# First-tile batching of the matmuls in the shared linear routine, and regrouping of the final output stores

A Trainium2 kernel in Tile, reviewed for correctness before it was run.

## The reference

~~~python
import math
import jax, jax.numpy as jnp
from jax import lax
import numpy as np
D_MODEL = 2048
BATCH = 1
SEQ = 256
DEPTH = 2
GRID_W = 64
CTX_LEN = 256
N_MLA_HEADS = 8
Q_RANK = 512
KV_RANK = 256
QK_NOPE = 128
QK_ROPE = 64
V_HEAD = 128
QK_HEAD = QK_NOPE + QK_ROPE
ATTN_SCALE = QK_HEAD ** -0.5
MLA_IN = Q_RANK + KV_RANK + QK_ROPE
MLA_OUT = N_MLA_HEADS * V_HEAD
Q_BLOCK = 128
ROPE_AXIS = QK_ROPE // 2
ROPE_FREQS = ROPE_AXIS // 2
ROPE_THETA = 10000.0
POOL_WIDTH = D_MODEL // 2
POOL_WINDOWS = (2, 4, 8, 16)
POOL_GROUPS = len(POOL_WINDOWS)
POOL_GROUP = POOL_WIDTH // POOL_GROUPS
IN_WIDTH = MLA_IN + POOL_WIDTH
EVEN_MIX_WIDTH = MLA_OUT + POOL_WIDTH
FOURIER_GROUPS = 4
FOURIER_GROUP = D_MODEL // FOURIER_GROUPS
D_FF = 4 * D_MODEL
EPS = 1e-6
N_EVEN = (DEPTH + 1) // 2
N_ODD = DEPTH // 2
kernel_name = 'hybrid_mla_pool_fourier_dit'
def rmsnorm(x, g):
    xf = x.astype(jnp.float32)
    y = xf * lax.rsqrt(jnp.mean(xf * xf, axis=-1, keepdims=True) + EPS)
    return (y * g.astype(jnp.float32)).astype(x.dtype)
def modulate(h, shift, scale):
    return h * (1 + scale) + shift
def axial_rope_tables(n):
    rows = n // GRID_W
    r = jnp.broadcast_to(jnp.arange(rows, dtype=jnp.float32)[:, None], (rows, GRID_W)).reshape(n)
    col = jnp.broadcast_to(jnp.arange(GRID_W, dtype=jnp.float32)[None, :], (rows, GRID_W)).reshape(n)
    inv = ROPE_THETA ** (-2.0 * jnp.arange(ROPE_FREQS, dtype=jnp.float32) / ROPE_AXIS)
    ang = jnp.stack([r[:, None] * inv, col[:, None] * inv], axis=1)
    ang = jnp.broadcast_to(ang[:, :, None, :], (n, 2, 2, ROPE_FREQS)).reshape(n, QK_ROPE)
    return jnp.cos(ang), jnp.sin(ang)
def rotate_half_axial(x):
    xr = x.reshape(x.shape[:-1] + (2, 2, ROPE_FREQS))
    return jnp.concatenate([-xr[..., 1:, :], xr[..., :1, :]], axis=-2).reshape(x.shape)
def apply_rope(x, cos, sin):
    return x * cos + rotate_half_axial(x) * sin
def mla_queries(p, q_norm, w_uq):
    b, n, _ = p.shape
    q = (rmsnorm(p[..., :Q_RANK], q_norm) @ w_uq).reshape(b, n, N_MLA_HEADS, QK_HEAD)
    return q[..., :QK_NOPE], q[..., QK_NOPE:]
def mla_keys(p, kv_norm, w_ukv):
    b, n, _ = p.shape
    kv_lat = p[..., Q_RANK:Q_RANK + KV_RANK]
    k_rope = p[..., Q_RANK + KV_RANK:MLA_IN]
    kv = (rmsnorm(kv_lat, kv_norm) @ w_ukv).reshape(b, n, N_MLA_HEADS, QK_NOPE + V_HEAD)
    return kv[..., :QK_NOPE], k_rope, kv[..., QK_NOPE:]
def attend(qn, qr, kn, kr, v):
    s = jnp.einsum('bqhd,bkhd->bhqk', qn, kn) + jnp.einsum('bqhr,bkr->bhqk', qr, kr)
    p = jax.nn.softmax(s.astype(jnp.float32) * ATTN_SCALE, axis=-1).astype(v.dtype)
    return jnp.einsum('bhqk,bkhd->bqhd', p, v)
def latent_attention(qn, qr, kn, kr, v):
    b, n, h, _ = qn.shape
    nb = n // Q_BLOCK
    def to_blocks(t):
        return jnp.moveaxis(t.reshape((b, nb, Q_BLOCK) + t.shape[2:]), 1, 0)
    out = lax.map(lambda qs: attend(qs[0], qs[1], kn, kr, v), (to_blocks(qn), to_blocks(qr)))
    return jnp.moveaxis(out, 0, 1).reshape(b, n, h * V_HEAD)
def multiscale_pool(u, w_pool, pool_scale):
    b, n, _ = u.shape
    ug = u.reshape(b, n, POOL_GROUPS, POOL_GROUP).astype(jnp.float32)
    cs = jnp.concatenate([jnp.zeros((b, 1, POOL_GROUPS, POOL_GROUP), jnp.float32),
                          jnp.cumsum(ug, axis=1)], axis=1)
    t = jnp.arange(n)
    means = []
    for gi, w in enumerate(POOL_WINDOWS):
        lo = jnp.clip(t - w // 2, 0, n)
        hi = jnp.clip(t + w // 2, 0, n)
        cg = cs[:, :, gi]
        means.append((cg[:, hi] - cg[:, lo]) / (hi - lo).astype(jnp.float32)[None, :, None])
    pooled = (jnp.stack(means, axis=2) - ug).astype(u.dtype)
    y = jnp.einsum('bngc,gcd->bngd', pooled, w_pool)
    return y.reshape(b, n, POOL_WIDTH) * pool_scale
def even_mixer(hx, hc, w_in, q_norm, w_uq, kv_norm, w_ukv, w_pool, pool_scale, w_out, cos, sin, ctx_out):
    px = hx @ w_in
    pc = hc @ w_in
    qn, qr = mla_queries(px, q_norm, w_uq)
    kn, kr, v = mla_keys(px, kv_norm, w_ukv)
    ckn, ckr, cv = mla_keys(pc, kv_norm, w_ukv)
    qr = apply_rope(qr, cos[:, None, :], sin[:, None, :])
    kr = apply_rope(kr, cos, sin)
    kn_all = jnp.concatenate([ckn, kn], axis=1)
    kr_all = jnp.concatenate([ckr, kr], axis=1)
    v_all = jnp.concatenate([cv, v], axis=1)
    attn_x = latent_attention(qn, qr, kn_all, kr_all, v_all)
    pool_x = multiscale_pool(px[..., MLA_IN:], w_pool, pool_scale)
    yx = jnp.concatenate([attn_x, pool_x], axis=-1) @ w_out
    if not ctx_out:
        return yx, None
    b, l, _ = hc.shape
    cqn, cqr = mla_queries(pc, q_norm, w_uq)
    attn_c = attend(cqn, cqr, ckn, ckr, cv).reshape(b, l, MLA_OUT)
    pool_c = multiscale_pool(pc[..., MLA_IN:], w_pool, pool_scale)
    yc = jnp.concatenate([attn_c, pool_c], axis=-1) @ w_out
    return yx, yc
def fourier_mixer(h, w_out):
    b, n, _ = h.shape
    hg = h.astype(jnp.float32).reshape(b, n, FOURIER_GROUPS, FOURIER_GROUP)
    f = jnp.fft.fftn(hg, axes=(1, 3), norm='ortho').real
    return f.reshape(b, n, D_MODEL).astype(h.dtype) @ w_out
def sq_relu_mlp(h, w1, w2):
    return jnp.square(jax.nn.relu(h @ w1)) @ w2
def setup_inputs(seed: int = 0) -> dict:
    key = jax.random.key(seed)
    ks = jax.random.split(key, 20)
    def nrm(k, shape, scale):
        return jax.random.normal(k, shape, jnp.float32) * scale
    return {
        'x': nrm(ks[0], (BATCH, SEQ, D_MODEL), 1.0),
        'c': nrm(ks[1], (BATCH, D_MODEL), 1.0),
        'ctx': nrm(ks[2], (BATCH, CTX_LEN, D_MODEL), 1.0),
        'c_ctx': nrm(ks[3], (D_MODEL,), 1.0),
        'w_mod': nrm(ks[4], (DEPTH, D_MODEL, 6 * D_MODEL), 0.5 * D_MODEL ** -0.5),
        'b_mod': nrm(ks[5], (DEPTH, 6 * D_MODEL), 0.02),
        'norm1': 1.0 + nrm(ks[6], (DEPTH, D_MODEL), 0.05),
        'norm2': 1.0 + nrm(ks[7], (DEPTH, D_MODEL), 0.05),
        'w_in': nrm(ks[8], (N_EVEN, D_MODEL, IN_WIDTH), D_MODEL ** -0.5),
        'q_norm': 1.0 + nrm(ks[9], (N_EVEN, Q_RANK), 0.05),
        'w_uq': nrm(ks[10], (N_EVEN, Q_RANK, N_MLA_HEADS * QK_HEAD), Q_RANK ** -0.5),
        'kv_norm': 1.0 + nrm(ks[11], (N_EVEN, KV_RANK), 0.05),
        'w_ukv': nrm(ks[12], (N_EVEN, KV_RANK, N_MLA_HEADS * (QK_NOPE + V_HEAD)), KV_RANK ** -0.5),
        'w_pool': nrm(ks[13], (N_EVEN, POOL_GROUPS, POOL_GROUP, POOL_GROUP), POOL_GROUP ** -0.5),
        'pool_scale': 1.0 + nrm(ks[14], (N_EVEN, POOL_WIDTH), 0.1),
        'w_out_even': nrm(ks[15], (N_EVEN, EVEN_MIX_WIDTH, D_MODEL), EVEN_MIX_WIDTH ** -0.5),
        'w_out_odd': nrm(ks[16], (N_ODD, D_MODEL, D_MODEL), D_MODEL ** -0.5),
        'w_mlp1': nrm(ks[17], (DEPTH, D_MODEL, D_FF), D_MODEL ** -0.5),
        'w_mlp2': nrm(ks[18], (DEPTH, D_FF, D_MODEL), D_FF ** -0.5),
        'final_norm': 1.0 + nrm(ks[19], (D_MODEL,), 0.05),
    }
def reference(x, c, ctx, c_ctx, w_mod, b_mod, norm1, norm2, w_in, q_norm, w_uq, kv_norm, w_ukv,
              w_pool, pool_scale, w_out_even, w_out_odd, w_mlp1, w_mlp2, final_norm):
    n = x.shape[1]
    cos, sin = axial_rope_tables(n)
    cos = cos.astype(x.dtype)
    sin = sin.astype(x.dtype)
    for l in range(DEPTH):
        last = l == DEPTH - 1
        even = l % 2 == 0
        i = l // 2
        mod_x = (jax.nn.silu(c) @ w_mod[l] + b_mod[l])[:, None, :]
        sh1, sc1, g1, sh2, sc2, g2 = jnp.split(mod_x, 6, axis=-1)
        hx = modulate(rmsnorm(x, norm1[l]), sh1, sc1)
        need_ctx = (not last) or even
        if need_ctx:
            mod_c = jax.nn.silu(c_ctx) @ w_mod[l] + b_mod[l]
            csh1, csc1, cg1, csh2, csc2, cg2 = jnp.split(mod_c, 6, axis=-1)
            hc = modulate(rmsnorm(ctx, norm1[l]), csh1, csc1)
        if even:
            yx, yc = even_mixer(hx, hc, w_in[i], q_norm[i], w_uq[i], kv_norm[i], w_ukv[i],
                                w_pool[i], pool_scale[i], w_out_even[i], cos, sin, not last)
        else:
            yx = fourier_mixer(hx, w_out_odd[i])
            yc = None if last else fourier_mixer(hc, w_out_odd[i])
        x = x + g1 * yx
        x = x + g2 * sq_relu_mlp(modulate(rmsnorm(x, norm2[l]), sh2, sc2), w_mlp1[l], w_mlp2[l])
        if not last:
            ctx = ctx + cg1 * yc
            ctx = ctx + cg2 * sq_relu_mlp(modulate(rmsnorm(ctx, norm2[l]), csh2, csc2),
                                          w_mlp1[l], w_mlp2[l])
    return rmsnorm(x, final_norm)
_drawn_inputs = setup_inputs
def setup_inputs(seed=0):
    import zlib
    import numpy as np
    out = dict(_drawn_inputs(seed))
    spreads = {}
    factors = {'ctx': 5.174,
     'norm1': 3.855,
     'q_norm': 8.0,
     'w_uq': 2.997,
     'kv_norm': 8.0,
     'pool_scale': 2.755,
     'norm2': 4.68}
    for name, (base, spread) in spreads.items():
        noise = np.random.default_rng([zlib.crc32(name.encode()), seed]).standard_normal(out[name].shape)
        drawn = base * np.exp(spread * noise) if base else spread * noise
        out[name] = __import__('jax').numpy.asarray(drawn.astype(out[name].dtype))
    for name, factor in factors.items():
        out[name] = (out[name] * factor).astype(out[name].dtype)
    return out
~~~

## The kernel before

This version passed the check below.

~~~python
import math
from contextlib import ExitStack
import numpy as np
import concourse.bass as bass
import concourse.tile as tile
from concourse import mybir
from concourse._compat import with_exitstack
F32 = mybir.dt.float32
F32R = mybir.dt.float32r
AF = mybir.ActivationFunctionType
ALU = mybir.AluOpType
AX = mybir.AxisListType
P = 128
T = 256
D = 2048
NB = D // P
DFF = 8192
NH = 8
NP = NH // 2
QR = 512
KVR = 256
EPS = 1e-6
FIRST = T / math.sqrt(T * 512)
SCALE = 192 ** -0.5
WINDOWS = (2, 4, 8, 16)
LATE = 2
V_N1 = (0, 16)
V_N2 = (32, 48)
V_FN = 64
V_QN = 80
V_KN = 84
V_PS = 86
V_BM = (94, 190)
V_END = 286
@with_exitstack
def hybrid_dit(ctx: ExitStack, tc: tile.TileContext, xT, ctxT, c2, cb_in, vecs, wmod_s, wmod0, wmod1,
               w_kq, w_pl, w_uq, w_ukv, w_pool, w_oe, w_oo, w1, w2,
               rope, band, ident_in, sel_in, dftc, dftn, out):
    nc = tc.nc
    ctx.enter_context(tc.manual_schedule(engines={mybir.EngineType.SP, mybir.EngineType.PE}))
    cp = ctx.enter_context(tc.tile_pool(name="cp", bufs=1))
    wp = ctx.enter_context(tc.tile_pool(name="wp", bufs=6))
    hp = ctx.enter_context(tc.tile_pool(name="hp", bufs=6))
    ap = ctx.enter_context(tc.tile_pool(name="ap", bufs=36))
    sp = ctx.enter_context(tc.tile_pool(name="sp", bufs=8))
    sq = ctx.enter_context(tc.tile_pool(name="sq", bufs=2))
    tp = ctx.enter_context(tc.tile_pool(name="tp", bufs=4))
    pp = ctx.enter_context(tc.tile_pool(name="pp", bufs=8, space=bass.MemoryType.PSUM))
    def unit(name="u"):
        return ap.tile([P, 512], F32R, name=name, tag="a")
    def funit(name="fu"):
        return ap.tile([P, 512], F32, name=name, tag="a")
    def scr(name="s"):
        return sp.tile([P, T], F32, name=name, tag="s")
    def stat(name):
        return sq.tile([P, T], F32, name=name, tag="st")
    def bank(name="mm"):
        return pp.tile([P, 512], F32, name=name, tag="mm")
    def tiny(n, name="t"):
        return tp.tile([P, 16], F32, name=name, tag=name)[:, :n]
    def half(b, i):
        return b[:, i * T:(i + 1) * T]
    def mm(o, l, r, start, stop):
        nc.tensor.matmul(o, l, r, start=start, stop=stop, skip_group_check=True)
    todo, late = [], []
    pace = [0.0, 0.0]
    whole = set()
    def mod_vector(l, which, norm=None):
        src = wmod0[which - 2] if l == 0 else wmod1[which]
        for j in range(NB):
            todo.append((l, which, norm, j, src[j]))
    def mod_step():
        l, which, norm, j, src = todo.pop(0)
        w = wp.tile([P, 2048], F32, name="W", tag="W")
        nc.sync.dma_start(w, src)
        late.append((w, l, which, norm, j))
    def mod_sums():
        while late:
            w, l, which, norm, j = late.pop(0)
            nc.vector.scalar_tensor_tensor(w, w, 1.0, cb, ALU.mult, ALU.mult,
                                           accum_out=mods[l][:, which, j:j + 1])
            if j == NB - 1:
                whole.add((l, which))
                v = mods[l][:, which]
                b = V_BM[l] + which * NB
                nc.vector.tensor_tensor(v, v, vec[:, b:b + NB], ALU.add)
                if norm is not None:
                    scales(mods[l], which, norm)
    def mod_rest():
        while todo:
            mod_step()
            mod_sums()
        mod_sums()
        pace[1] = 0.0
    def load(src, n=2048):
        mod_sums()
        w = wp.tile([P, 2048], F32, name="W", tag="W")
        nc.sync.dma_start(w[:, :n], src)
        pace[1] += pace[0]
        while pace[1] >= 1 and todo:
            pace[1] -= 1
            mod_step()
        return w
    def split(w, lo, n, nn):
        h = hp.tile([P, 1024], F32R, name="H", tag="H")
        l = hp.tile([P, 1024], F32R, name="L", tag="L")
        nc.scalar.copy(h[:, :n], w[:, lo:lo + n])
        nc.vector.tensor_tensor(l[:, :n], w[:, lo:lo + n], h.bitcast(F32)[:, :n], ALU.subtract)
        return [(h[:, i:i + nn], l[:, i:i + nn]) for i in range(0, n, nn)]
    def split_act(u, src, n=T):
        nc.scalar.copy(u[:, :n], src)
        nc.vector.tensor_tensor(u[:, n:2 * n], src, u.bitcast(F32)[:, :n], ALU.subtract)
    def split_pair(h, l, src):
        nc.scalar.copy(h, src)
        nc.vector.tensor_tensor(l, src, h.bitcast(F32), ALU.subtract)
    def wide(ps, wts, j, acts, first, last):
        js = slice(j * P, (j + 1) * P)
        n = len(wts)
        for k, (h, l) in enumerate(wts):
            mm(ps, h[:, js], acts[k], first and k == 0, False)
            mm(ps[:, T:], l[:, js], acts[k][:, :T], False, last and k == n - 1)
    def wides(outs, wts, acts, first, last, done):
        n = len(wts)
        for j, ps in enumerate(outs):
            for k, (h, _) in enumerate(wts):
                mm(ps, h[:, j * P:(j + 1) * P], acts[k], first and k == 0, False)
        for j, ps in enumerate(outs):
            for k, (_, l) in enumerate(wts):
                mm(ps[:, T:], l[:, j * P:(j + 1) * P], acts[k][:, :T], False, last and k == n - 1)
            if last:
                done(j)
    def narrow(o, wts, j, acts, first, last):
        js = slice(j * P, (j + 1) * P)
        n = len(wts)
        for k, (h, l) in enumerate(wts):
            mm(o, h[:, js], acts[k][:, :T], first and k == 0, False)
            mm(o, h[:, js], acts[k][:, T:], False, False)
            mm(o, l[:, js], acts[k][:, :T], False, last and k == n - 1)
    def plain(o, wts, j, acts, first, last):
        js = slice(j * P, (j + 1) * P)
        n = len(wts)
        for k, w in enumerate(wts):
            mm(o, w[:, js], acts[k], first and k == 0, last and k == n - 1)
    def linear(tiles, acts, evac, nb=4, slim=False, drain=False):
        own = slim and drain
        if own:
            ps = [half(bank(), 0) for _ in range(nb)]
        elif slim:
            banks = [bank() for _ in range(nb // 2)]
            ps = [half(banks[j // 2], j % 2) for j in range(nb)]
        else:
            ps = [bank() for _ in range(nb)]
        for i, (srcs, k0) in enumerate(tiles):
            for s, src in enumerate(srcs):
                w = load(src)
                final = i == len(tiles) - 1
                for k in (0, 2):
                    wts = split(w, k * 512, 1024, 512)
                    first, last = i == 0 and k == 0, final and k == 2
                    part = acts[k0 + k:k0 + k + 2]
                    whole_tile = not slim and i > 0 and not (drain and final)
                    if whole_tile and k == 0:
                        held = wts
                        yield
                        continue
                    if whole_tile:
                        wts, part = held + wts, acts[k0:k0 + 4]
                    if drain and final:
                        if k == 0:
                            held = wts
                            yield
                            continue
                        wts, part = held + wts, acts[k0:k0 + 4]
                    elif not slim:
                        wides(ps[4 * s:4 * s + 4], wts, part, first, last,
                              lambda j: evac(4 * s + j, ps[4 * s + j]))
                        yield
                        continue
                    for j in range(4):
                        o = ps[4 * s + j]
                        if slim:
                            narrow(o, wts, j, part, first and (own or j % 2 == 0), last and (own or j % 2 == 1))
                        else:
                            wide(o, wts, j, part, first, last)
                        if last and (own or not slim):
                            evac(4 * s + j, o)
                        elif last and j % 2:
                            evac(4 * s + j - 1, ps[4 * s + j - 1])
                            evac(4 * s + j, o)
                    yield
    def run(steps):
        for _ in steps:
            pass
    def weave(main, filler):
        for n in main:
            for _ in range(n):
                next(filler, None)
        run(filler)
    def sumsq(acc, src, first):
        if first:
            nc.scalar.square(acc, src)
        else:
            q = scr("q")
            nc.scalar.square(q, src)
            nc.vector.tensor_tensor(acc, acc, q, ALU.add)
    def token_sums(ps, src, n, first, last, nb=2):
        for b in range(nb):
            mm(ps[:, b:b + 1], src[:, b * P:(b + 1) * P], ones[n], first and b == 0, last and b == nb - 1)
    def rstd(ps, nb=2, first=False):
        v, s, r, a = (tiny(4, m)[:, :nb] for m in ("va", "sd", "rr", "nw"))
        if first:
            nc.scalar.activation(s, ps[:, :nb], AF.Sqrt, bias=eps)
        nc.vector.tensor_scalar(v, ps[:, :nb], EPS, None, ALU.add)
        if not first:
            nc.scalar.activation(s, v, AF.Sqrt)
        nc.vector.reciprocal(r, s)
        nc.vector.tensor_tensor(a, r, r, ALU.mult)
        nc.vector.scalar_tensor_tensor(a, a, -0.5, v, ALU.mult, ALU.mult)
        nc.vector.scalar_tensor_tensor(r, a, 1.5, r, ALU.add, ALU.mult)
        return r
    def awake(acts, n):
        if n:
            o = bank("wk")
            for i in range(n):
                mm(o, acts[i][:, :P], acts[i], i == 0, i == n - 1)
    def rstd_of(parts, acts=(), n=0):
        ps = bank("var")
        for i, a in enumerate(parts):
            if i == 1:
                awake(acts, n)
            token_sums(ps, a, D, i == 0, i == len(parts) - 1)
        return rstd(ps, 2, len(parts) > 1)
    def spread(r, nb=2):
        o = bank("rb")
        for b in range(nb):
            d = scr("dg")[:, :P]
            nc.vector.tensor_scalar(d, ident, r[:, b:b + 1], None, ALU.mult)
            mm(o[:, b * P:(b + 1) * P], one, d, True, True)
        return o[:, :nb * P]
    def modulated(src, r, scol, bcol):
        u = unit("h")
        t = scr("xr")
        nc.vector.scalar_tensor_tensor(t, src, scol, r, ALU.mult, ALU.mult)
        nc.scalar.activation(u[:, :T], t, AF.Identity, bias=bcol)
        nc.vector.scalar_tensor_tensor(u[:, T:], t, bcol, u.bitcast(F32)[:, :T], ALU.add, ALU.subtract)
        return u
    def scales(m, which, norm, lo=0, n=NB):
        v = m[:, which, lo:lo + n]
        nc.vector.scalar_tensor_tensor(v, v, 1.0, vec[:, norm + lo:norm + lo + n], ALU.add, ALU.mult)
    def renorm(acc, l, wsc, wsh, acts):
        assert (l, wsc) in whole and (l, wsh) in whole
        r = rstd_of(acc, acts, 5)
        awake(acts, 6)
        r = spread(r)
        awake(acts, 8)
        return [modulated(x[:, i], r, mods[l][:, wsc, i:i + 1], mods[l][:, wsh, i:i + 1]) for i in range(NB)]
    c2s = cp.tile([P, 32], F32, name="c2s")
    nc.sync.dma_start(c2s, c2)
    one = cp.tile([P, P], F32, name="one")
    nc.gpsimd.memset(one, 1.0)
    own = cp.tile([P, 2], F32, name="own")
    nc.gpsimd.memset(own, 0.0)
    nc.gpsimd.memset(own[:64, 0:1], 1.0)
    nc.gpsimd.memset(own[64:, 1:2], 1.0)
    eps = cp.tile([P, 1], F32, name="eps")
    nc.gpsimd.memset(eps, EPS)
    ones = {}
    for n in (D, QR, KVR):
        ones[n] = cp.tile([P, 1], F32, name=f"ones{n}")
        nc.gpsimd.memset(ones[n], 1.0 / n)
    vec = cp.tile([P, V_END], F32, name="vec")
    ident = cp.tile([P, P], F32, name="ident")
    sel = cp.tile([P, 2], F32, name="sel")
    cb = cp.tile([P, D], F32, name="cb")
    x = cp.tile([P, NB, T], F32, name="x")
    mods = [cp.tile([P, 6, NB], F32, name=f"mods{l}") for l in range(2)]
    cmod = cp.tile([P, 2, NB], F32, name="cmod")
    def column(i):
        return vec[:, i:i + 1]
    csil = cp.tile([P, 2, NB], F32, name="csil")
    nc.scalar.activation(csil.rearrange("p a b -> p (a b)"), c2s, AF.Silu)
    cstf = funit("cstf").rearrange("p (k s) -> p k s", s=32)
    nc.gpsimd.memset(cstf, 0.0)
    nc.vector.tensor_copy(cstf[:, :, 0], csil[:, 0])
    nc.vector.tensor_copy(cstf[:, :, 1], csil[:, 1])
    def start_tile(row, g, which, kh):
        w = load(wmod_s[which * 8 + g, kh])
        o = half(row, 1 - which)
        for kb in range(8):
            j = 32 * (kb % 4)
            mm(o[j:j + 32], cstf[:, 8 * kh + kb, :], w[:, kb * T:(kb + 1) * T],
               which == 1 and kh == 0 and kb < 4, which == 0 and kh == 1 and kb > 3)
    def start_columns(row, g):
        rs = funit("rows")
        nc.scalar.copy(rs, row)
        tr = bank("mtr")
        for which in (1, 0):
            for j in range(2):
                i = 2 * which + j
                lo = (1 - which) * T + j * P
                mm(tr[:, 2 * i:2 * i + 2], rs[:, lo:lo + P], sel, True, True)
        trv = tr[:, :8].rearrange("p (w j s) -> p w j s", w=2, s=2)
        b = vec[:, V_BM[0]:V_BM[0] + 2 * NB].rearrange("p (w n) -> p w n", n=NB)[:, :, 2 * g:2 * g + 2]
        for m, s in ((cmod, 1), (mods[0], 0)):
            nc.vector.tensor_tensor(m[:, 0:2, 2 * g:2 * g + 2], trv[:, :, :, s], b, ALU.add)
            scales(m, 1, V_N1[0], 2 * g, 2)
    qa = [bank(f"qa{i}") for i in range(2)]
    ka = [bank(f"ka{i}") for i in range(3)]
    pu0 = [bank(f"pu{tb}") for tb in range(2)]
    hx, hc, cx = [], [], []
    def by_token(us, k, h, l):
        for tb in range(2):
            ts, tl = slice(tb * P, (tb + 1) * P), slice(T + tb * P, T + (tb + 1) * P)
            mm(us[tb], hx[k][:, ts], h, k == 0, False)
            mm(us[tb], hx[k][:, ts], l, False, False)
            mm(us[tb], hx[k][:, tl], h, False, k == NB - 1)
    def latents(g, wkq):
        ks = (2 * g, 2 * g + 1)
        def keys(s, u, k, h, l):
            for j in range(3):
                js = slice(j * P, (j + 1) * P)
                o = half(ka[j], s)
                mm(o, h[:, js], u[:, :T], k == 0 and s == 1, False)
                mm(o, h[:, js], u[:, T:], False, False)
                mm(o, l[:, js], u[:, :T], False, k == NB - 1 and s == 0)
        for k in ks:
            hx.append(modulated(x[:, k], rx, mods[0][:, 1, k:k + 1], mods[0][:, 0, k:k + 1]))
            if k % 2 == 0:
                kv = split(wkq, 0, 768, 384)
        wq = split(wkq, 768, 1024, 512)
        for n, k in enumerate(ks):
            keys(1, hx[k], k, *kv[n])
            for j in range(4):
                narrow(half(qa[j // 2], j % 2), wq[n:n + 1], j, hx[k:k + 1], k == 0 and j % 2 == 0,
                       k == NB - 1 and j % 2 == 1)
            yield
        for k in ks:
            hc.append(modulated(cx[k // 2][:, k % 2], rc, cmod[:, 1, k:k + 1], cmod[:, 0, k:k + 1]))
        for n, k in enumerate(ks):
            keys(0, hc[k], k, *kv[n])
        yield
    def pooling_input(g):
        pl = split(wpl[g // 2], 1024 * (g % 2), 1024, 512)
        for n in range(2):
            by_token(pu0, 2 * g + n, *pl[n])
            yield
    def chain(*parts):
        for p in parts:
            yield from p
    accs = [stat("accx"), stat("accc")]
    wide_ = hp.tile([P, 1024], F32, name="sqx", tag="L")
    for i in range(0, NB, 4):
        v = x[:, i:i + 4]
        nc.sync.dma_start(v, xT[:, i:i + 4])
        v = v.rearrange("p a b -> p (a b)")
        if i == 0:
            nc.scalar.square(wide_, v)
        else:
            q = hp.tile([P, 1024], F32, name="sq", tag="H")
            nc.scalar.square(q, v)
            nc.vector.tensor_tensor(wide_, wide_, q, ALU.add)
    nc.vector.tensor_tensor(wide_[:, :512], wide_[:, :512], wide_[:, 512:], ALU.add)
    nc.vector.tensor_tensor(accs[0], wide_[:, :T], wide_[:, T:2 * T], ALU.add)
    nc.sync.dma_start(vec, vecs)
    nc.sync.dma_start(sel, sel_in)
    nc.sync.dma_start(ident, ident_in)
    rxc = funit("rxc")
    rx, rc = half(rxc, 0), half(rxc, 1)
    nc.scalar.copy(rx, spread(rstd_of(accs[:1])))
    def context():
        acc = hp.tile([P, 512], F32, name="sqc", tag="L")
        for i in range(0, NB, 2):
            cx.append(funit("cx").rearrange("p (a b) -> p a b", b=T))
            nc.sync.dma_start(cx[-1], ctxT[:, i:i + 2])
            v = cx[-1].rearrange("p a b -> p (a b)")
            if i == 0:
                nc.scalar.square(acc, v)
            else:
                q = hp.tile([P, 512], F32, name="sq", tag="H")
                nc.scalar.square(q, v)
                nc.vector.tensor_tensor(acc, acc, q, ALU.add)
        nc.vector.tensor_tensor(accs[1], acc[:, :T], acc[:, T:2 * T], ALU.add)
        nc.scalar.copy(rc, spread(rstd_of(accs[1:])))
    wpl = []
    lat = iter(())
    for g in range(8):
        row = bank("mrow")
        for which in (1, 0):
            for kh in range(2):
                start_tile(row, g, which, kh)
            next(lat, None)
        wkq = load(w_kq[g], 1792)
        if g in (0, 2, 5, 7):
            wpl.append(load(w_pl[0, len(wpl)]))
        start_columns(row, g)
        run(lat)
        lat = latents(g, wkq)
        if g == 0:
            next(lat)
            next(lat)
            run(pooling_input(0))
            context()
        elif g == 7:
            lat = chain(lat, pooling_input(6), pooling_input(7))
        elif g != 4:
            lat = chain(lat, pooling_input(g if g < 4 else g - 1))
    nc.sync.dma_start(cb, cb_in)
    nc.scalar.activation(cb, cb, AF.Silu)
    run(lat)
    ropet = funit("ropet")
    nc.sync.dma_start(ropet.rearrange("p (a b) -> p a b", b=T), rope)
    bandt = [funit(f"band{i}") for i in range(4)]
    for i in range(4):
        nc.sync.dma_start(bandt[i], band[:, i])
    mod_vector(0, 2)
    mod_vector(0, 4, V_N2[0])
    mod_vector(0, 3)
    pace[0] = 1.75
    mixed = []
    def residual(l, which, stats, slim=False):
        def at(ng):
            def evac(j, ps):
                i = 4 * ng + j
                if (l, which) not in whole:
                    mod_sums()
                assert (l, which) in whole
                g = mods[l][:, which, i:i + 1]
                if not slim:
                    t = scr("rt")
                    nc.scalar.mul(t, half(ps, 1), g)
                nc.vector.scalar_tensor_tensor(x[:, i], ps[:, :T], g, x[:, i], ALU.mult, ALU.add)
                if not slim:
                    nc.vector.tensor_tensor(x[:, i], x[:, i], t, ALU.add)
                if stats is not None and i < NB - LATE:
                    sumsq(stats[0], x[:, i], i == 0)
                elif stats is not None:
                    stats.append(scr("late"))
                    nc.scalar.square(stats[-1], x[:, i])
                if stats is not None and (l, which) == (1, 5) and i < NB - LATE:
                    nc.scalar.mul(x[:, i], x[:, i], column(V_FN + i))
            return evac
        return at
    def pooling():
        ut = [[funit("ut") for hf in range(2)] for tb in range(2)]
        for tb in range(2):
            nc.scalar.copy(ut[tb][0], pu0[tb])
        us = [bank(f"pu{tb}") for tb in range(2)]
        for kt in range(4):
            w = load(w_pl[1, kt])
            for i in range(2):
                for n, (h, l) in enumerate(split(w, 1024 * i, 1024, 512)):
                    by_token(us, 4 * kt + 2 * i + n, h, l)
                yield
        for tb in range(2):
            nc.scalar.copy(ut[tb][1], us[tb])
        yield
        pooled = []
        for g in range(4):
            ps = bank("pl")
            for j in range(2):
                fs = slice((g % 2) * T + j * P, (g % 2) * T + (j + 1) * P)
                for tb in range(2):
                    mm(half(ps, j), ut[tb][g // 2][:, fs], half(bandt[g], tb), j == 0 and tb == 0, j == 1 and tb == 1)
            pooled.append(funit("pl"))
            nc.scalar.copy(pooled[g], ps)
            if g % 2:
                yield
        w = load(w_pool)
        for g in range(4):
            ps = bank("po")
            for j in range(2):
                plain(half(ps, j), [w[:, k * 256:(k + 1) * 256] for k in (2 * g, 2 * g + 1)], j,
                      [half(pooled[g], 0), half(pooled[g], 1)], j == 0, j == 1)
            for j in range(2):
                u = unit("mx")
                sc, o = column(V_PS + 2 * g + j), half(ps, j)
                nc.scalar.mul(u[:, :T], o, sc)
                nc.vector.scalar_tensor_tensor(u[:, T:], o, sc, u.bitcast(F32)[:, :T], ALU.mult, ALU.subtract)
                mixed.append(u)
            if g % 2:
                yield
        for ng in range(4):
            yield from linear([((w_oe[ng, kt],), 4 * kt - 8) for kt in (2, 3)], mixed,
                              residual(0, 2, None, True)(ng), 4, True)
    attn = []
    def rotary(s):
        r = scr("rot")
        nc.vector.stream_shuffle(r, s, list(range(16, 32)) + list(range(16)))
        nc.vector.tensor_tensor(s, s, half(ropet, 0), ALU.mult)
        nc.vector.tensor_tensor(r, r, half(ropet, 1), ALU.mult)
        nc.vector.tensor_tensor(s, s, r, ALU.add)
    def attention():
        squares = []
        for b in ka[:2] + qa:
            squares.append(funit("lq"))
            nc.scalar.square(squares[-1], b)
        yield 1
        var = bank("var")
        for j in range(2):
            token_sums(var, squares[j], KVR, j == 0, j == 1, 4)
        sk = rstd(var, 4)
        var = bank("var")
        for j in range(4):
            token_sums(var, half(squares[2 + j // 2], j % 2), QR, j == 0, j == 3)
        sq_ = rstd(var)
        yield 1
        rk, rq = funit("rk"), scr("rq")
        nc.scalar.copy(rk, spread(sk, 4))
        nc.scalar.copy(rq, spread(sq_))
        kvh, kvl, ql = [], [], []
        for j in range(2):
            f = funit("kvf")
            nc.vector.scalar_tensor_tensor(f, ka[j], column(V_KN + j), rk, ALU.mult, ALU.mult)
            kvh.append(unit("kvh"))
            kvl.append(unit("kvl"))
            split_pair(kvh[j], kvl[j], f)
        for j in range(4):
            f = scr("ql")
            nc.vector.scalar_tensor_tensor(f, half(qa[j // 2], j % 2), column(V_QN + j), rq,
                                           ALU.mult, ALU.mult)
            ql.append(unit("qls"))
            split_act(ql[j], f)
        kr = funit("kr")
        nc.scalar.copy(kr, ka[2])
        rotary(half(kr, 1))
        krh, krl = unit("krh"), unit("krl")
        split_pair(krh, krl, kr)
        yield 2
        def project(pr):
            w = load(w_ukv[pr], 1024)
            wkv = split(w, 0, 1024, 512)
            kn, vt = [], []
            for j in range(2):
                js = slice(j * P, (j + 1) * P)
                ps = bank("kn")
                for k in range(2):
                    h, l = wkv[k]
                    mm(ps, h[:, js], kvh[k], k == 0, False)
                    mm(ps, h[:, js], kvl[k], False, False)
                    mm(ps, l[:, js], kvh[k], False, k == 1)
                kn.append((unit("knh"), unit("knl")))
                split_pair(*kn[j], ps)
            w = load(w_uq[pr], 1536)
            wuq = split(w, 0, 768, 384) + split(w, 768, 768, 384)
            ps = bank("qr")
            narrow(half(ps, 0), wuq, 2, ql, True, True)
            f = scr("qr")
            nc.scalar.copy(f, half(ps, 0))
            rotary(f)
            qr = (unit("qrh"), unit("qrl"))
            for j in range(2):
                nc.scalar.mul(half(qr[0], j), f, own[:, j:j + 1])
                nc.vector.scalar_tensor_tensor(half(qr[1], j), f, own[:, j:j + 1], half(qr[0], j).bitcast(F32),
                                               ALU.mult, ALU.subtract)
            ps = bank("qn")
            for j in range(2):
                narrow(half(ps, j), wuq, j, ql, j == 0, j == 1)
            qn = (unit("qnh"), unit("qnl"))
            split_pair(*qn, ps)
            for tb in range(2):
                ps = bank("v")
                for i in range(2):
                    ts = slice((2 * tb + i) * P, (2 * tb + i + 1) * P)
                    for k in range(2):
                        h, l = wkv[k]
                        mm(half(ps, i), kvh[k][:, ts], h[:, T:], k == 0 and i == 0, False)
                        mm(half(ps, i), kvl[k][:, ts], h[:, T:], False, False)
                        mm(half(ps, i), kvh[k][:, ts], l[:, T:], False, k == 1 and i == 1)
                vt.append(funit("v"))
                nc.scalar.copy(vt[tb], ps)
            return qn, qr, kn, vt
        def scores(head):
            (qn, qr, kn, vt), j = head
            got = []
            for qb in range(2):
                ps = bank("sc")
                qs = slice(j * T + qb * P, j * T + (qb + 1) * P)
                for (qh, ql_), (kh, kl) in ((qn, kn[j]), (qr, (krh, krl))):
                    mm(ps, qh[:, qs], kh, kh is kn[j][0], False)
                    mm(ps, qh[:, qs], kl, False, False)
                    mm(ps, ql_[:, qs], kh, False, kh is krh)
                mx, sm, rs = tiny(1, "mx"), tiny(1, "sm"), tiny(1, "rc")
                nc.vector.reduce_max(mx, ps, axis=AX.X)
                nc.vector.tensor_scalar(mx, mx, -SCALE, None, ALU.mult)
                p = funit("p")
                nc.scalar.activation(p, ps, AF.Exp, bias=mx, scale=SCALE, accum_out=sm)
                nc.vector.reciprocal(rs, sm)
                nc.scalar.mul(p, p, rs)
                got.append(p)
            return got
        def turned(ps_):
            us = []
            for kk in range(2):
                tr = bank("tr")
                for i in range(2):
                    for qb in range(2):
                        kb = 2 * kk + i
                        nc.tensor.transpose(tr[:, i * T + qb * P:i * T + (qb + 1) * P],
                                            ps_[qb][:, kb * P:(kb + 1) * P], ident)
                us.append(funit("pu"))
                nc.scalar.copy(us[-1], tr)
            return us
        def values(head, us):
            (qn, qr, kn, vt), j = head
            ps = bank("pv")
            o = half(ps, 0)
            for kb in range(4):
                vs = slice((kb % 2) * T + j * P, (kb % 2) * T + (j + 1) * P)
                mm(o, vt[kb // 2][:, vs], half(us[kb // 2], kb % 2), kb == 0, kb == 3)
            a = unit("at")
            split_act(a, o)
            attn.append(a)
        pair = project(0)
        yield 1
        p = scores((pair, 0))
        yield 2
        for h in range(NH):
            us = turned(p)
            head = (pair, h % 2)
            if h < NH - 1:
                if h % 2:
                    pair = project(h // 2 + 1)
                    yield 1
                p = scores((pair, (h + 1) % 2))
            else:
                yield 1
            values(head, us)
            yield 2
    weave(attention(), pooling())
    acc = [stat("acc0")]
    for ng in range(4):
        run(linear([((w_oe[ng, kt],), 4 * kt) for kt in (0, 1)], attn, residual(0, 2, acc, True)(ng), 4, True, ng == 3))
    mod_rest()
    pace[0] = 0.0
    h = renorm(acc, 0, 4, 3, attn)
    def mlp(l, h, acc, paces):
        count = [0]
        def paced(steps):
            for i, _ in enumerate(steps):
                if i % 2:
                    count[0] += 1
                    pace[0] = next(p for n, p in paces if count[0] < n)
        for ch in range(4):
            hid = []
            def evac(j, ps):
                b, s = scr("b"), scr("g")
                nc.scalar.copy(b, half(ps, 1))
                nc.vector.tensor_tensor(s, half(ps, 0), b, ALU.add)
                r, f = scr("rl"), scr("hd")
                nc.scalar.activation(r, s, AF.Relu)
                nc.scalar.square(f, r)
                u = unit("hid")
                split_act(u, f)
                hid.append(u)
            for ng in range(4):
                paced(linear([((w1[l, 4 * ch + ng, kt],), 4 * kt) for kt in range(4)], h, evac))
            for ng in range(4):
                end = ch == 3 and ng == 3
                paced(linear([((w2[l, ch, ng, kt],), 4 * kt) for kt in range(4)], hid,
                             residual(l, 5, acc if ch == 3 else None, end)(ng), 4, end, end))
    mod_vector(0, 5)
    mod_vector(1, 1, V_N1[1])
    mod_vector(1, 0)
    mod_vector(1, 2)
    mod_vector(1, 4, V_N2[1])
    mod_vector(1, 3)
    acc = [stat("acc1")]
    mlp(0, h, acc, ((7, 0.0), (18, 1.5), (126, 0.7), (999, 0.0)))
    wc = load(dftc)
    cw = []
    for i in range(4):
        cw.append((unit("ch"), unit("cl")))
        split_pair(*cw[i], wc[:, i * 512:(i + 1) * 512])
    wn = load(dftn, 1024)
    assert (1, 1) in whole and (1, 0) in whole
    h = []
    for i in range(NB):
        u, g = unit("h"), mods[1][:, 1, i:i + 1]
        nc.scalar.mul(u[:, :T], x[:, i], g)
        nc.vector.scalar_tensor_tensor(u[:, T:], x[:, i], g, u.bitcast(F32)[:, :T], ALU.mult, ALU.subtract)
        h.append(u)
    pos = []
    freq = []
    shifts = tiny(12, "sft")
    def tables(r):
        for i in range(4):
            u, w, c = unit("pos"), wn[:, i * T:(i + 1) * T], r[:, i % 2:i % 2 + 1]
            nc.scalar.mul(u[:, :T], w, c)
            nc.vector.scalar_tensor_tensor(u[:, T:], w, c, u.bitcast(F32)[:, :T], ALU.mult, ALU.subtract)
            pos.append(u)
    def shifted():
        ps = bank("sf")
        for o, lo, m in ((ps[:, :4], 0, P), (ps[:, 4:8], P, P), (ps[:1, 8:12], T, 1)):
            for k in range(4):
                mm(o, wc[:, k * 512 + lo:k * 512 + lo + m], mods[1][:, 0, k:NB:4], lo == 0 and k == 0, k == 3)
        nc.scalar.mul(shifts[:, :8], ps[:, :8], FIRST)
        nc.scalar.mul(shifts[:, 8:12], ps[:, :4], FIRST)
        nc.scalar.mul(shifts[:1, 8:12], ps[:1, 8:12], FIRST)
    def channels(g):
        st = []
        for th in range(2):
            hs, ls = slice(th * P, (th + 1) * P), slice(T + th * P, T + (th + 1) * P)
            ps = bank("f1")
            for k in range(4):
                u = h[4 * g + k]
                wh, wl = cw[k]
                mm(ps, u[:, hs], wh, k == 0, False)
                mm(ps, u[:, hs], wl, False, False)
                mm(ps, u[:, ls], wh, False, k == 3)
            ah = hp.tile([P, 640], F32R, name="ah", tag="H")
            al = hp.tile([P, 640], F32R, name="al", tag="L")
            nc.scalar.copy(ah[:, :512], ps)
            nc.scalar.copy(ah[:, 513:640], ps[:, 1:P])
            nc.scalar.copy(ah[:, 512:513], ps[:, 256:257])
            nc.vector.tensor_tensor(al[:, :512], ps, ah.bitcast(F32)[:, :512], ALU.subtract)
            nc.vector.tensor_copy(al[:, 513:640], al.bitcast(F32)[:, 1:P])
            nc.vector.tensor_copy(al[:, 512:513], al.bitcast(F32)[:, 256:257])
            nc.vector.memset(ah.bitcast(F32)[:, 256:257], 0.0)
            nc.vector.memset(al.bitcast(F32)[:, 256:257], 0.0)
            st.append((ah, al))
        return st
    def positions(st):
        def part(o, lo, which, first):
            for th in range(2):
                ah, al = st[th]
                u = pos[2 * which + th]
                ls = slice(lo, lo + P)
                mm(o, ah[:, ls], u[:, :T], first and th == 0, False)
                mm(o, ah[:, ls], u[:, T:], False, False)
                mm(o, al[:, ls], u[:, :T], False, th == 1)
        p0, p1, pm = bank("p0"), bank("p1"), bank("pm")
        part(half(p0, 0), 0, 0, True)
        part(half(p0, 1), 256, 1, False)
        part(half(pm, 0), 512, 0, True)
        part(half(p1, 0), 128, 0, True)
        part(half(p1, 1), 384, 1, False)
        q0, q1 = scr("q0"), scr("q1")
        nc.scalar.copy(q0, half(p0, 1))
        nc.scalar.copy(q1, half(p1, 1))
        g = len(freq) // 4
        for a, b, op, c in ((p0, q0, ALU.subtract, 0), (p1, q1, ALU.subtract, 4), (pm, q0, ALU.add, 8),
                            (p1, q1, ALU.add, 4)):
            f = scr("ff")
            nc.vector.tensor_tensor(f, half(a, 0), b, op)
            nc.vector.tensor_tensor(f[:, :1], f[:, :1], shifts[:, c + g:c + g + 1], ALU.add)
            freq.append(unit("fr"))
            split_act(freq[-1], f)
    st = [channels(0)]
    r = rstd_of(acc)
    tables(r)
    st.append(channels(1))
    shifted()
    for g in range(2, 4):
        st.append(channels(g))
        positions(st[g - 2])
    positions(st[2])
    st = st[3]
    acc = [stat("acc2")]
    for ng in range(4):
        steps = linear([((w_oo[ng, kt],), 4 * kt) for kt in range(4)], freq, residual(1, 2, acc, ng == 3)(ng),
                       4, ng == 3, ng == 3)
        if ng == 0:
            for _ in range(4):
                next(steps)
            positions(st)
        run(steps)
    mod_rest()
    h = renorm(acc, 1, 4, 3, freq)
    mod_vector(1, 5)
    acc = [stat("acc3")]
    mlp(1, h, acc, ((9, 0.0), (999, 1.7)))
    r = rstd_of(acc)
    for i in range(NB - LATE, NB):
        nc.scalar.mul(x[:, i], x[:, i], column(V_FN + i))
    r = spread(r)
    for i in range(0, NB, 2):
        o = funit("o").rearrange("p (a b) -> p a b", b=T)
        nc.vector.tensor_tensor(o, x[:, i:i + 2], r[:, None, :].to_broadcast([P, 2, T]), ALU.mult)
        nc.sync.dma_start(out[:, i:i + 2], o)
def _cols(v):
    return v.reshape(-1, P).T
def _pack(w, nn=512, nk=4):
    k, n = w.shape
    t = w.reshape(k // (P * nk), nk, P, n // nn, nn).transpose(3, 0, 2, 1, 4)
    return np.ascontiguousarray(t).reshape(n // nn, k // (P * nk), P, nk * nn)
def _tables():
    n = np.arange(T)
    inv = 10000.0 ** (-2.0 * np.arange(16) / 32)
    inv = inv.astype(np.float32)
    ang = np.concatenate([np.tile((n // 64)[:, None].astype(np.float32) * inv, (1, 2)),
                          np.tile((n % 64)[:, None].astype(np.float32) * inv, (1, 2))], 1)
    sign = np.tile(np.repeat([-1.0, 1.0], 16), 2)
    rope = np.stack([np.tile(np.cos(ang).T, (2, 1)), np.tile((np.sin(ang) * sign).T, (2, 1))], 1)
    band = []
    for w in WINDOWS:
        lo, hi = np.clip(n - w // 2, 0, T), np.clip(n + w // 2, 0, T)
        m = ((n[:, None] >= lo) & (n[:, None] < hi)) / (hi - lo) - np.eye(T)
        band.append(m.reshape(2, P, T).transpose(1, 0, 2).reshape(P, 2 * T))
    band = np.stack(band, 1)
    c = np.arange(512)[:, None].astype(np.float64)
    k = np.arange(512)[None]
    dft = np.where(k <= 256, np.cos(2 * np.pi * ((c * k) % 512) / 512),
                   np.sin(2 * np.pi * ((c * (k - 256)) % 512) / 512))
    dftc = dft.reshape(4, P, 512).transpose(1, 0, 2).reshape(P, 2048)
    a = 2 * np.pi * (np.outer(n, n) % T) / T
    s = 1.0 / math.sqrt(T * 512)
    dftn = np.stack([np.cos(a) * s, np.sin(a) * s]).reshape(2, 2, P, T).transpose(2, 0, 1, 3).reshape(P, 1024)
    sel = np.zeros((P, 2))
    sel[0::32, 0] = sel[1::32, 1] = 1
    return [np.ascontiguousarray(t, dtype=np.float32) for t in (rope, band, np.eye(P), sel, dftc, dftn)]
def _layout(x, c, ctx, c_ctx, w_mod, b_mod, norm1, norm2, w_in, q_norm, w_uq, kv_norm, w_ukv,
            w_pool, pool_scale, w_out_even, w_out_odd, w_mlp1, w_mlp2, final_norm):
    a = {}
    a["xT"] = x[0].T.reshape(NB, P, T).transpose(1, 0, 2)
    a["ctxT"] = ctx[0].T.reshape(NB, P, T).transpose(1, 0, 2)
    a["c2"] = np.concatenate([_cols(c[0]), _cols(c_ctx)], 1)
    a["cb"] = np.broadcast_to(c, (P, D))
    a["vecs"] = np.concatenate([_cols(v) for v in (
        norm1[0], norm1[1], norm2[0], norm2[1], final_norm, q_norm[0], kv_norm[0], pool_scale[0],
        b_mod[0], b_mod[1])], 1)
    a["wmod_s"] = _pack(w_mod[0][:, :2 * D], T, 8)
    a["wmod0"] = w_mod[0][:, 2 * D:].T.reshape(4, NB, P, D)
    a["wmod1"] = w_mod[1].T.reshape(6, NB, P, D)
    wi = w_in[0]
    a["w_kq"] = np.concatenate([
        _pack(np.concatenate([wi[:, 512:832], wi[:, 768:832]], 1), 384, 2)[0], _pack(wi[:, :512], 512, 2)[0]], 2)
    a["w_pl"] = _pack(wi[:, 832:])
    uq = w_uq[0].reshape(QR, NP, 2, 192)
    uq = np.concatenate([uq[..., :128].reshape(QR, NP, 256), uq[..., 128:].reshape(QR, NP, 128)], 2)
    a["w_uq"] = _pack(uq.reshape(QR, NP * 384), 384)[:, 0]
    ukv = w_ukv[0].reshape(KVR, NP, 2, 2, 128).transpose(0, 1, 3, 2, 4).reshape(KVR, NP * 512)
    a["w_ukv"] = _pack(ukv, 512, 2)[:, 0]
    a["w_pool"] = w_pool[0].reshape(8, P, 256).transpose(1, 0, 2).reshape(P, 2048)
    a["w_oe"] = _pack(w_out_even[0])
    f = np.arange(P)
    perm = np.concatenate([g * 512 + np.concatenate([f, P + f, np.where(f == 0, 256, 512 - f), 384 - f])
                           for g in range(4)])
    a["w_oo"] = _pack(w_out_odd[0][perm])
    a["w1"] = np.stack([_pack(w_mlp1[l]) for l in range(2)])
    a["w2"] = np.stack([np.stack([_pack(w_mlp2[l][i * D:(i + 1) * D]) for i in range(4)]) for l in range(2)])
    for name, t in zip(("rope", "band", "ident", "sel", "dftc", "dftn"), _tables()):
        a[name] = t
    return {n: np.ascontiguousarray(t) for n, t in a.items()}
def kernel(**inputs):
    import concourse.bacc as _bacc
    from concourse.bass_utils import run_bass_kernel_spmd as _run
    arrays = _layout(**{n: np.asarray(t) for n, t in inputs.items()})
    nc = _bacc.Bacc("TRN2", target_bir_lowering=False, num_devices=1)
    args = [nc.dram_tensor(f"in_{n}", t.shape, mybir.dt.from_np(t.dtype), kind="ExternalInput").ap()
            for n, t in arrays.items()]
    args.append(nc.dram_tensor("out_t", (P, NB, T), F32, kind="ExternalOutput").ap())
    with tile.TileContext(nc) as tc:
        hybrid_dit(tc, *args)
    r = _run(nc, [{f"in_{n}": t for n, t in arrays.items()}], core_ids=[0])
    got = r.results[0]["out_t"].reshape(P, NB, T)
    return np.ascontiguousarray(got.transpose(1, 0, 2).reshape(D, T).T).reshape(1, T, D)
~~~

## The change

In non-slim calls the linear routine already holds the first half of a weight tile and issues all four contraction blocks together for every tile after the first. This version extends that to the first tile, except where the activations have only just been produced; there a new `fresh` flag keeps the half-tile start so that TensorE can begin early. The last normalisation and store now runs as one block, seven pairs and one block, so the first store starts sooner and the last one is shorter.

~~~diff
--- before.py
+++ after.py
@@ -140,9 +140,9 @@
         js = slice(j * P, (j + 1) * P)
         n = len(wts)
         for k, w in enumerate(wts):
             mm(o, w[:, js], acts[k], first and k == 0, last and k == n - 1)
-    def linear(tiles, acts, evac, nb=4, slim=False, drain=False):
+    def linear(tiles, acts, evac, nb=4, slim=False, drain=False, fresh=False):
         own = slim and drain
         if own:
             ps = [half(bank(), 0) for _ in range(nb)]
         elif slim:
@@ -157,15 +157,16 @@
                 for k in (0, 2):
                     wts = split(w, k * 512, 1024, 512)
                     first, last = i == 0 and k == 0, final and k == 2
                     part = acts[k0 + k:k0 + k + 2]
-                    whole_tile = not slim and i > 0 and not (drain and final)
+                    whole_tile = not slim and (i > 0 or not fresh) and not (drain and final)
                     if whole_tile and k == 0:
                         held = wts
                         yield
                         continue
                     if whole_tile:
                         wts, part = held + wts, acts[k0:k0 + 4]
+                        first = i == 0
                     if drain and final:
                         if k == 0:
                             held = wts
                             yield
@@ -652,9 +653,9 @@
                 u = unit("hid")
                 split_act(u, f)
                 hid.append(u)
             for ng in range(4):
-                paced(linear([((w1[l, 4 * ch + ng, kt],), 4 * kt) for kt in range(4)], h, evac))
+                paced(linear([((w1[l, 4 * ch + ng, kt],), 4 * kt) for kt in range(4)], h, evac, fresh=ch + ng == 0))
             for ng in range(4):
                 end = ch == 3 and ng == 3
                 paced(linear([((w2[l, ch, ng, kt],), 4 * kt) for kt in range(4)], hid,
                              residual(l, 5, acc if ch == 3 else None, end)(ng), 4, end, end))
@@ -757,9 +758,9 @@
     st = st[3]
     acc = [stat("acc2")]
     for ng in range(4):
         steps = linear([((w_oo[ng, kt],), 4 * kt) for kt in range(4)], freq, residual(1, 2, acc, ng == 3)(ng),
-                       4, ng == 3, ng == 3)
+                       4, ng == 3, ng == 3, ng == 0)
         if ng == 0:
             for _ in range(4):
                 next(steps)
             positions(st)
@@ -772,12 +773,12 @@
     r = rstd_of(acc)
     for i in range(NB - LATE, NB):
         nc.scalar.mul(x[:, i], x[:, i], column(V_FN + i))
     r = spread(r)
-    for i in range(0, NB, 2):
-        o = funit("o").rearrange("p (a b) -> p a b", b=T)
-        nc.vector.tensor_tensor(o, x[:, i:i + 2], r[:, None, :].to_broadcast([P, 2, T]), ALU.mult)
-        nc.sync.dma_start(out[:, i:i + 2], o)
+    for i, n in [(0, 1)] + [(i, 2) for i in range(1, NB - 1, 2)] + [(NB - 1, 1)]:
+        o = funit("o").rearrange("p (a b) -> p a b", b=T)[:, :n]
+        nc.vector.tensor_tensor(o, x[:, i:i + n], r[:, None, :].to_broadcast([P, n, T]), ALU.mult)
+        nc.sync.dma_start(out[:, i:i + n], o)
 def _cols(v):
     return v.reshape(-1, P).T
 def _pack(w, nn=512, nk=4):
     k, n = w.shape
~~~

## The check

The check is the build for the chip, then a run in the instruction-level simulator with its race detector on. The run must end, and the outputs must be finite and agree with the reference within bounds. The ways it can end:

A. it passes
B. a data race: two accesses to the same memory (SBUF, PSUM or DRAM) that nothing orders, a PSUM bank conflict among them
C. a semaphore race: a wait that different increments can meet, or an increment or clear that is not ordered with a wait and can change what the wait sees
D. deadlock or hang: instructions wait on each other for ever, whether the build finds the cycle, the simulator stops, or the run times out
E. NaN or inf turns up in an output or on the way
F. wrong values: finite, but they differ from the reference by more than the check allows
G. a read of memory that was never written or still holds another tile's data, or an access out of bounds
H. the build refuses the kernel: no space, an operand or instruction that the hardware rules do not allow, or a check of the builder such as low-precision accumulation
I. the chip stops the program with an error

## The review, before the run

**Start and stop flags in `linear`.** This is the riskiest part.
- The first tile is now held too, so its matmuls are issued on the `k == 2` trip. There the old expression `first = i == 0 and k == 0` would be False, and the bank would add to stale data.
- The line `first = i == 0` inside `if whole_tile:` repairs this. `wides` then starts with `first and k == 0`, where `k` runs over the four held weight blocks, so there is exactly one start per output bank.
- That start covers the full 512 columns, so the later `ps[:, T:]` matmuls accumulate on written columns. `last` is still `final and k == 2`, and each bank gets one stop.

**Pairing of weights and activations.** `held + wts` has four pairs, and `acts[k0:k0 + 4]` has four activations in the same order. The products are unchanged; only the order of summation moves.

**Which calls change.**
- Slim calls are excluded by `not slim`, which covers pooling, `w_oe`, and the final `w2` and `w_oo` groups. `drain` is true only together with `slim`.
- The changed calls are `w1` except chunk 0 group 0, every non-slim `w2`, and `w_oo` groups 1 and 2.
- The positional call `4, ng == 3, ng == 3, ng == 0` lands on `nb, slim, drain, fresh`. `fresh=ch + ng == 0` parses as `(ch + ng) == 0`.

**Yield counts.** A held tile yields once at `k == 0` and once after `wides`, so there are still two yields per tile. `paced` therefore counts the same, the order of `load` and `mod_step` is unchanged, and the `whole` assertions see the same state. For `w_oo` group 0, four `next` calls still consume tiles 0 and 1. They need `freq[0:8]`, and twelve entries exist by then.

**Slots of H and L (6 each).** A whole tile holds two of each. Nothing allocates H or L between the held half and the second half, because `paced` only sets `pace[0]`. Three tiles fit, and later tiles already used this pattern. PE consumes in program order, so no release waits on an allocation after the second half of its own weight tile.

**W slots (6).** Both splits free a W tile without waiting for its own matmuls, apart from needing H and L slots. Those slots are freed by earlier PE work.

**PSUM banks (8).** Each non-slim linear takes four. Two consecutive linears overlap, and the evacuation of the older four is written before the banks are needed again.

**Units (36).** `h` takes 16 and `hid` 16, which leaves 4. Beyond those 4, the hidden units of the next chunk reuse slots whose last reader is `w2` group 3 of the previous chunk, earlier on PE. When `w2` starts, all 16 `hid` entries have been appended.

**Output loop.**
- The blocks are (0,1), then (1,2) through (13,2), then (15,1), which cover 0 to 15 once each.
- For `n = 1`, `o`, `x[:, i:i + 1]` and `r[:, None, :].to_broadcast([P, 1, T])` all have shape [128, 1, 256]. This broadcast of 1 to 1 is the one new operand form.
- `o` is sliced before both the write and the DMA, so the unwritten half of a single-block unit is never read.
- Only `r` comes from PSUM, so the VectorE rule of one PSUM tensor input holds.
- Blocks 14 and 15 receive their `V_FN` scaling just above the loop; the others received it in `residual`.

**Ordering and numerics.** In this kernel Tile tracks all dependencies, and the change adds no manual semaphore. No new function, dtype or division appears. Reordering an fp32 sum is far below any reasonable bound.

**Least trusted place.** The override `first = i == 0` deserves the least trust, since one missing or duplicated start would silently corrupt a bank. Traced through, it is right.

Chances: A 94%, B 0.5%, C 0.5%, D 1.5%, E 0.5%, F 1.5%, G 0.5%, H 1%, I 0%.

Forecast: A

## The result

The version passed the check. It also gave the right result on a Trainium2 chip.

## An earlier try

An earlier version of this change read memory that it had not written, or went out of bounds:

~~~text
RuntimeError: Attempt to read data for psum tensor mm_4278 (id: 133) accessed memory that's potentially conflicting with
  - wk_3958 (line 58, id: 126)
~~~

From that version to this one:

~~~diff
--- before.py
+++ after.py
@@ -165,6 +165,7 @@
                         continue
                     if whole_tile:
                         wts, part = held + wts, acts[k0:k0 + 4]
+                        first = i == 0
                     if drain and final:
                         if k == 0:
                             held = wts
~~~

## Which parts matter

Each of these was run through the same check:

- the change without its part at lines 161 to 161 (from `whole_tile = not slim and i > 0 and not (drain and final)`) of the kernel before: passed the check
- the change without its part at lines 776 to 779 (from `for i in range(0, NB, 2):`) of the kernel before: passed the check

## Why

The riskiest place is the start flag of the first tile in `linear`. With the new condition `whole_tile = not slim and (i > 0 or not fresh) and not (drain and final)`, tile 0 of a non-slim, non-fresh call keeps its first half in `held`. It issues no matmul until the `k == 2` trip.

On that trip the ordinary expression for `first`, `i == 0 and k == 0`, is False. The added line `first = i == 0` makes it True for tile 0 and leaves it False for tiles 1 to 3. `wides` then passes `first and k == 0`, where `k` counts the four held blocks, so each bank gets one start. The first matmul streams all 512 columns of `acts[k]`, so the later `ps[:, T:]` matmuls add to columns already written.

The earlier try decides this point. It lacked only `first = i == 0`, and the simulator refused a read of `mm_4278` that conflicted with `wk_3958`. The name `mm` is the default of `bank()`, which `linear` uses for its outputs, and `wk` comes from `o = bank("wk")` in `awake`. Both take slots of the one tag `"mm"` with 8 buffers.

A matmul without a start reads its destination in order to accumulate where the written bit is set, and that bank still held the warm-up product. In code order the first non-slim call without `fresh` is `w1` group 1 of chunk 0 in `mlp(0, ...)`, soon after `renorm` has used its `wk` banks. That fits the message, but the message does not name the call.

The opposite slip, a start on every held tile, would discard the partial sum of the tiles before it and give wrong finite values. That is not run.

The run without the line-161 part passed. There `whole_tile` needs `i > 0` again, so `first = i == 0` yields False, which is what it was before. The override is therefore harmless on its own and is needed only with the wider condition.

The remaining numbers hold by code:
- `held + wts` gives four weight blocks in order, matched by `part = acts[k0:k0 + 4]`.
- `last` is still `final and k == 2`, so there is one stop per bank.
- A held tile still yields twice, so `paced` and the four `next(steps)` calls for `w_oo` advance as before. Group 0 has `fresh` true there, so its issue order is unchanged. Its first two tiles need `freq[0:8]`, and three `positions` calls have appended twelve.
- No call takes H or L slots between the two halves of a held tile. Tiles 1 to 3 already held two of each in the version before.

The output loop covers 1 + 7 × 2 + 1 = 16 blocks, each once. `o` is sliced with `[:, :n]` before the write and the store, so the unwritten half of a single-block unit is never read. Without the slice, the operand shapes of a single block would not match; that is not run. The run with the old pairs also passed, so neither form of the loop matters for the result.

The evidence does not settle whether `fresh` is needed for correctness. No run omits it alone, and by the code it changes the issue and summation order of the first tile's matmuls and not their products. No run shown measures the time gained.

## On a chip

The version gave the right result on a Trainium2 chip, so for the values of that run nothing is left open. Had the start been missing, the chip need not have stopped: the PSUM page of the Trainium skill says a matmul without the flag adds where the written bit is set, with no error. Whether the change is faster rests on nothing shown.

## The review in hindsight

The forecast was right, and the deciding step was the first one. The review took the old expression to the `k == 2` trip, found it False, and showed that "The line `first = i == 0` inside `if whole_tile:` repairs this." The earlier try failed without exactly that line, so the place named as least trusted was the one that mattered.

One statement is too broad for this check: "one missing or duplicated start would silently corrupt a bank". A missing start was not silent in the simulator. It stopped with a read of a bank that still belonged to `wk_3958`. On a chip the word would be apt, for the reason given above; that was not run.

The counts of yields, blocks and changed calls agree with the code and with the passing runs.

## What to carry to other kernels

When a change moves the first matmul of an accumulation to a later trip of a loop, recompute the start flag on that trip; a condition tied to the old trip leaves the bank without a start. For an accumulation that has its bank to itself, check that it gets exactly one start and one stop over all its tiles. For each column later added to, check whether the start wrote it or only cleared its written bit, in which case the first matmul there overwrites. The Trainium skill's PSUM page says a wrong flag raises no error on the chip, so a simulator run that tracks which tile owns a bank is worth having beside a comparison with the reference.
